# A change to a kernel

A Trainium2 kernel in raw Bass. Each change is traced through the code before it is run; then its result is given, and at the end why.

## The inputs

From the reference program:

~~~python
D_MODEL = 1024
BATCH = 1
SEQ = 512
DEPTH = 2
N_META = 16
BLOCK_Q = 128
MIX_WIDTH = D_MODEL // 2
V_HEAD_DIM = 64
MLA_HEADS = MIX_WIDTH // V_HEAD_DIM
QK_NOPE_DIM = 64
QK_ROPE_DIM = 32
QK_HEAD_DIM = QK_NOPE_DIM + QK_ROPE_DIM
Q_LORA_RANK = 3 * D_MODEL // 8
KV_LORA_RANK = D_MODEL // 4
ROPE_BASE = 10000.0
CONV_WIDTH = MIX_WIDTH
CONV_K = 3
S5_WIDTH = MIX_WIDTH
S5_GROUP = 16
S5_GROUPS = S5_WIDTH // S5_GROUP
S5_STATE = 64
N_BRANCH = 3
D_FF = 128 * ((8 * D_MODEL // 3 + 127) // 128)
ALPHA = (2.0 * DEPTH) ** 0.25
BETA = (8.0 * DEPTH) ** -0.25
LN_EPS = 1e-5
RMS_EPS = 1e-6
IN_SPLITS = (Q_LORA_RANK, KV_LORA_RANK, QK_ROPE_DIM, CONV_WIDTH, CONV_WIDTH, CONV_WIDTH, S5_WIDTH, N_BRANCH * D_MODEL)
D_IN = sum(IN_SPLITS)
kernel_name = "hybrid_mla_shortconv_s5_deepnorm_macaron"
~~~

The reference program's inputs, by name, type and shape:

~~~text
x: float32 [1, 512, 1024]
meta: float32 [16, 1024]
ffn1_w_gate: float32 [2, 1024, 2816]
ffn1_w_up: float32 [2, 1024, 2816]
ffn1_w_down: float32 [2, 2816, 1024]
ln1_g: float32 [2, 1024]
ln1_b: float32 [2, 1024]
w_in: float32 [2, 1024, 5792]
mla_q_norm_g: float32 [2, 384]
mla_w_uq: float32 [2, 384, 768]
mla_kv_norm_g: float32 [2, 256]
mla_w_ukv: float32 [2, 256, 1024]
mla_w_o: float32 [2, 512, 1024]
conv_w: float32 [2, 3, 512]
conv_b: float32 [2, 512]
conv_w_out: float32 [2, 512, 1024]
s5_a_re: float32 [2, 32, 64]
s5_a_im: float32 [2, 32, 64]
s5_log_dt: float32 [2, 32]
s5_b_re: float32 [2, 32, 64, 16]
s5_b_im: float32 [2, 32, 64, 16]
s5_c_re: float32 [2, 32, 16, 64]
s5_c_im: float32 [2, 32, 16, 64]
s5_d: float32 [2, 32, 16]
s5_w_glu: float32 [2, 512, 512]
s5_b_glu: float32 [2, 512]
s5_w_out: float32 [2, 512, 1024]
w_o: float32 [2, 1024, 1024]
ln2_g: float32 [2, 1024]
ln2_b: float32 [2, 1024]
ffn2_w_gate: float32 [2, 1024, 2816]
ffn2_w_up: float32 [2, 1024, 2816]
ffn2_w_down: float32 [2, 2816, 1024]
ln3_g: float32 [2, 1024]
ln3_b: float32 [2, 1024]
~~~

## The kernel

This version passes the check below. Parts that the changes do not touch are left out, as marked.

~~~python
import numpy as np
import concourse.bass as bass
from concourse import mybir
from contextlib import ExitStack
P = 128
D_MODEL, SEQ, DEPTH, N_META = 1024, 512, 2, 16
L = SEQ + N_META
HALF = L // 2
TB = 3
SUM_AT = 272
MIX = D_MODEL // 2
HEADS, NOPE, ROPE, VDIM = 8, 64, 32, 64
# ... lines 13 to 17 left out
ALPHA = (2.0 * DEPTH) ** 0.25
LN_EPS, RMS_EPS = 1e-5, 1e-6
KD, NF, MT = D_MODEL // P, D_FF // P, MIX // P
# ... lines 21 to 25 left out
NQ = len(KT)
# ... lines 27 to 72 left out
PC_LN = 0
PC_QG, PC_KG = 48, 51
PC_CW, PC_CB = 53, 65
PC_GB, PC_D = 69, 73
PC_N = 77
# ... lines 78 to 83 left out
class Span:
    def __init__(self, first, blocks):
# ... lines 86 to 88 left out
        self.halves = [slice(first, first + self.half), slice(first + self.half, L)]
EVERY, OWN = Span(0, TB), Span(N_META, 2)
def stream(l):
    return OWN if l == DEPTH - 1 else EVERY
def norm_span(n):
    return OWN if n >= 3 * DEPTH - 2 else EVERY
# ... lines 95 to 115 left out
def build(nc, t):
# ... lines 117 to 120 left out
    with ctx:
# ... lines 122 to 134 left out
        xh, _ = new("x_hi", [P, KD, L], f32r)
        xhf = xh.bitcast(f32)
        xl, o = new("x_lo", [P, KD, L], f32r)
        xlf = xl.bitcast(f32)
# ... lines 139 to 151 left out
        par, _ = new("par", [P, PC_N])
# ... lines 153 to 214 left out
        ps = ctx.enter_context(nc.psum_tensor("ps", [P, 8, 512], f32))
# ... lines 216 to 236 left out
        x_ready = [sem("x_ready_a"), sem("x_ready_b")]
        z_half = [sem("z_half_a"), sem("z_half_b")]
        half_done, ln_dev, ln_root = sem("half_done"), sem("ln_dev"), sem("ln_root")
        ln_out = [sem("ln_out_a"), sem("ln_out_b")]
# ... lines 241 to 247 left out
        ln_mean, ln_var, ln_scaled, ln_hi = sem("ln_mean"), sem("ln_var"), sem("ln_scaled"), sem("ln_hi")
# ... lines 249 to 287 left out
        def _(sp):
# ... lines 289 to 326 left out
            for l in range(DEPTH):
# ... lines 328 to 349 left out
                            for n in range(2):
                                load(l, c + 1 + n, i * 8, 4 * P,
                                     rows(w_in, l, n * 4 * P, 4, h * P + (C_G + D_MODEL), P), 4)
                        load(l, c + 3, i * 8, MT * P, rows(t["conv_w_out"], l, 0, MT, h * P, P), MT)
                with sp.Fori(0, KD // 2) as i:
                    for b in range(2):
                        for n, (r, w) in enumerate(((2, "s5_w_out"), (0, "mla_w_o"))):
                            c = B_MERGE + 4 * b + 2 * n
                            load(l, c, i * 8, 8 * P,
                                 rows(w_in, l, 0, KD, (i * 2 + b) * P + (C_G + r * D_MODEL), P), KD)
                            load(l, c + 1, i * 8, MT * P, rows(t[w], l, 0, MT, (i * 2 + b) * P, P), MT)
                with sp.Fori(0, KD // 4) as i:
                    for n in range(4):
                        load(l, B_WO + n, i * 4, 8 * P, rows(t["w_o"], l, 0, KD, (i * 4 + n) * P, P), KD)
                ffn(l, B_FFN2, t["ffn2_w_gate"], t["ffn2_w_up"], t["ffn2_w_down"])
            for h, cols in enumerate(OWN.halves):
                t0, t1 = cols.start, cols.stop
                for k in range(KD):
                    sp.wait_ge(ln_out[h], (DEPTH - 1 if h == 0 else 3 * DEPTH - 1) * KD + k + 1)
                    sp.dma_start(t["out"][k * P:(k + 1) * P, t0 - N_META:t1 - N_META], z[:, k, t0:t1]).then_inc(out_written, 16)
            sp.wait_ge(out_written, 32 * KD)
        @block.gpsimd
        def _(pool):
            def split(l, c, it_chunks=0):
                s, n = c % SLOTS, COLS[c % CH]
                pool.wait_ge(w_rounded, l * CH + it_chunks + (c + 1))
                pool.tensor_tensor(w_lo[:, s, 0:n], w_raw[:, c % RAW, 0:n], w_hi[:, s, 0:n].bitcast(f32),
                                   ALU.subtract).then_inc(w_split, 1)
            def ffn(l, b0):
                for part, ((f0, nf), at_) in enumerate(zip(PARTS, PART_AT)):
                    with pool.Fori(1 if part == 0 else 0, nf // 2) as i:
                        for n in range(4):
                            split(l, b0 + at_ + n, i * 4)
                    with pool.Fori(0, KD // 4) as i:
                        for n in range(4):
                            split(l, b0 + at_ + 2 * nf + n, i * 4)
            def root(l, which, h):
                sp = norm_span(l * 3 + which)
                pool.wait_ge(ln_var, (l * 3 + which) * 2 + (h + 1))
                v = tok_root[0:sp.tok, h, 0:sp.blocks]
                pool.tensor_tensor(v, v, minus_half[0:sp.tok, :].to_broadcast([sp.tok, sp.blocks]),
                                   ALU.pow).then_inc(ln_root, 1)
            def norm(l, which, c0):
                root(l, which, 0)
                if l * 3 + which < 3 * DEPTH - 1:
# ... lines 395 to 407 stand in the diff
            for l in range(DEPTH):
                ffn(l, B_FFN1)
                norm(l, 0, B_M1)
                for c in range(B_M1 + SLOTS, B_HEAD):
                    split(l, c)
                for b0 in (B_HEAD, B_MERGE):
                    with pool.Fori(0, 4) as i:
                        for n in range(8):
                            split(l, b0 + n, i * 8)
                for c in range(B_WO, B_FFN2):
                    split(l, c)
                norm(l, 1, B_FFN2)
                ffn(l, B_FFN2)
                norm(l, 2, CH)
        @block.tensor
        def _(pe):
            pe.sem_inc(chunk_done, SLOTS)
            pe.sem_inc(t_done, 2)
            pe.sem_inc(ln_stat, 2)
            pe.sem_inc(ln_wide, 2)
            def split_ready(l, c, it_chunks=0):
                pe.wait_ge(w_split, l * CH + it_chunks + (c + 1 + RAW))
            def rounded(l, c, it_chunks=0):
                pe.wait_ge(w_rounded, l * CH + it_chunks + (c + 1))
            def product(out, c, k0, hi, lo, n_tiles, first, last, m=P, at=0, split=None, halves=(0, 1), behind=(),
                        sp=EVERY):
                s = c % SLOTS
                for n, (w, x) in enumerate(((w_hi, hi), (w_hi, lo), (w_lo, hi))):
                    if 0 < n <= len(behind):
                        behind[n - 1]()
                    if n == 2 and split is not None:
                        split_ready(*split)
                    for k in range(n_tiles):
                        cols = slice((at + k) * m, (at + k + 1) * m)
                        for h in halves:
                            ins = nc.tensor.matmul(out[0:m, h], w[:, s, cols], x[:, k0 + k, sp.halves[h]],
                                                   start=first and k == 0 and n == 0,
                                                   stop=last and k == n_tiles - 1 and n == 2)
                return ins
            def by_tiles(l, outs, c, hi, lo, ready, n0, nk=KD, halves=(0, 1), free=(), at_tile=None, then=None,
                         sp=EVERY, rests_last=False):
                for k in range(nk):
                    if k == at_tile:
                        then()
                    for j, out in enumerate(outs):
# ... lines 453 to 458 left out
                        for n, (w, x) in enumerate(((w_hi, hi), (w_hi, lo), (w_lo, hi))[:2 if rests_last else 3]):
                            if k == 0 and n == 2:
                                split_ready(l, c + j)
                            for h in halves:
                                ins = nc.tensor.matmul(out[:, h], w[:, (c + j) % SLOTS, k * P:(k + 1) * P],
                                                       x[:, k, sp.halves[h]],
                                                       start=k == 0 and n == 0, stop=k == nk - 1 and n == 2)
                        if k == nk - 1 and 1 in halves:
                            ins.then_inc(chunk_done, 1)
                for j, out in enumerate(outs if rests_last else ()):
                    split_ready(l, c + j)
                    for k in range(nk):
                        for h in halves:
                            nc.tensor.matmul(out[:, h], w_lo[:, (c + j) % SLOTS, k * P:(k + 1) * P],
                                             hi[:, k, sp.halves[h]], start=False, stop=k == nk - 1)
            def first_products(l, c, x0, n):
                sp = norm_span(n)
                by_tiles(l, [pair(0, sp), pair(1, sp)], c, xh, xl, x_ready[0], x0, halves=(0,), sp=sp,
# ... lines 477 to 480 left out
                product(pair(2, sp), c + 2, 0, xh, xl, KD, True, True, split=(l, c + 2), halves=(0,), sp=sp, behind=spreads)
                rounded(l, c + 3)
                product(pair(3, sp), c + 3, 0, xh, xl, KD, True, True, split=(l, c + 3), halves=(0,), sp=sp)
                by_tiles(l, [pair(0, sp), pair(1, sp)], c, xh, xl, x_ready[1], x0, halves=(1,), sp=sp)
                for j in (2, 3):
                    product(pair(j, sp), c + j, 0, xh, xl, KD, True, True, halves=(1,), sp=sp).then_inc(chunk_done, 1)
            def sum_over_features(src, out, sp=EVERY, by=ones):
                for h in range(2):
                    ins = nc.tensor.matmul(out[:, h], by[:], src[:, sp.halves[h]], start=True, stop=True)
                return ins
            def layer_norm_first(l, which):
# ... lines 492 to 494 left out
                sp = norm_span(n)
                sum_over_features(about, pair(2, sp), sp, ones_hi).then_inc(ln_stat, 1)
            def layer_norm_sums(n, h):
                pe.wait_ge(ln_sums, n * 3 + (h + 3))
                sp = norm_span(n)
                for src, bank in ((stat[:, 1], 4 + h), (stat[:, 2], 6 + h)):
                    for j in range(sp.blocks):
                        t0 = sp.halves[h].start + j * sp.tok
# ... lines 503 to 505 left out
            def spread(n, h, src, bank):
                sp = norm_span(n)
# ... lines 508 to 518 left out
            def last_tiles(l, which, c, hi, lo, nk):
                n = l * 3 + which
                sp = norm_span(n)
                t0 = takes_at(l, which, (len(PARTS) - 1) * (which != 1))
                for h in range(2):
                    for d in range(WHOLE, KD):
# ... lines 525 to 531 left out
                        for p, (w, x) in enumerate(((w_hi, hi), (w_hi, lo), (w_lo, hi))):
# ... lines 533 to 536 left out
                            for k in range(nk):
                                ins = nc.tensor.matmul(ps[:, bank, 0:sp.half], w[:, s, k * P:(k + 1) * P],
                                                       x[:, k, sp.halves[h]], start=p == 0 and k == 0,
# ... lines 540 to 545 left out
            def ffn(l, b0, w):
                x0 = l * 24 + w * 16
                sp = stream(l) if w else EVERY
                for part, ((f0, nf), at_) in enumerate(zip(PARTS, PART_AT)):
# ... lines 550 to 558 left out
                    with loop(pe, 1 if part == 0 else 0, nf // 2) as i:
                        for j in range(2):
# ... lines 561 to 563 left out
                            product(pair(2 * j, sp), c, 0, xh, xl, KD, True, True, split=(l, c, i * 4), sp=sp).then_inc(chunk_done, 1)
# ... lines 565 to 567 left out
                            product(pair(2 * j + 1, sp), c + 1, 0, xh, xl, KD, True, True, split=(l, c + 1, i * 4), sp=sp).then_inc(chunk_done, 1)
# ... lines 569 to 606 left out
            def m1(l):
                pe.wait_ge(m1_taken, l * (N_M1 - 1) + SLOTS)
                first_products(l, B_M1, l * 24 + 8, l * 3)
                for n in range(SLOTS, N_M1):
# ... lines 611 to 617 left out
                    product(pair(n % 4), c, 0, xh, xl, KD, True, True, split=(l, c)).then_inc(chunk_done, 1)
# ... lines 619 to 636 left out
            def conv(l):
                for n in range(3 * MT):
# ... lines 639 to 650 left out
                    product(pair(CONV_PAIR[n]), c, 0, xh, xl, KD, True, True, split=(l, c)).then_inc(chunk_done, 1)
# ... lines 652 to 716 left out
            def heads(l):
# ... lines 718 to 727 left out
                def gate(i, b, part, k_there=True):
# ... lines 729 to 733 left out
                    ins = product(pair(own_pair(i, b), stream(l)), c, 4 * part, xh, xl, 4, part == 0, part == 1,
# ... lines 735 to 847 left out
            def merge(l):
                with loop(pe, 0, KD // 2) as i:
                    for b in range(2):
                        for r, (yhi, ylo) in enumerate(((sh, sl), (oh, ol))):
# ... lines 852 to 858 left out
                            product(pair(2 * (n % 2), stream(l)), c, 0, xh, xl, KD, True, True, split=(l, c, i * 8),
# ... lines 860 to 879 left out
            for l in range(DEPTH):
# ... lines 881 to 887 left out
                merge(l)
                w_o(l)
                ffn(l, B_FFN2, 1)
            layer_norm_sums(3 * DEPTH - 1, 1)
            spread_mean(3 * DEPTH - 1, 1)
            spread_root(3 * DEPTH - 1, 1)
        @block.scalar
        def _(act):
            def ACTV(out, in_, f=ACT.Copy, **kw):
                return nc.scalar.activation(out, in_, f, **kw)
            def round_ahead(l, c, per4=0, i=None, times=1):
                c += AHEAD
                if l == DEPTH - 1 and c >= CH:
                    return
                if isinstance(i, int):
                    c, i = c + i * per4 * SLOTS, None
                n = max(COLS[c % CH], COLS[(c + (times - 1) * per4 * SLOTS) % CH])
                v, free = l * (CH // RAW) + (c // RAW + 1), l * CH + (c + 1)
                if i is not None:
                    v, free = v + i * (per4 * SLOTS // RAW), free + i * (per4 * SLOTS)
                act.wait_ge(chunk_done, free)
                act.wait_ge(w_loaded[c % RAW], v * 16)
                ACTV(w_hi[:, c % SLOTS, 0:n], w_raw[:, c % RAW, 0:n]).then_inc(w_rounded, 1)
            def square(l, which, k, h=None):
                n = l * 3 + which
                sp = norm_span(n)
                cols = sp.all if h is None else sp.halves[h]
                if h is None:
                    act.wait_ge(ln_dev, n + 1)
                    act.wait_ge(z_taken, takes_at(l, which, (len(PARTS) - 1) * (which != 1)) + (k + 3))
                else:
                    act.wait_ge(z_half[h], n * 4 + (k - 3) + 4 * h)
                if k == 0:
                    ins = ACTV(pair(3, sp), two(z[:, k, cols]), ACT.Square)
                else:
                    ins = ACTV(stat[:, 3 + k % 2, cols], z[:, k, cols], ACT.Square)
                ins.then_inc(ln_square, 1)
            def norm_tile(l, which, k, h):
                n = l * 3 + which
                sp = norm_span(n)
                col = PC_LN + which * 16 + 8 + k
                act.wait_ge(ln_scaled, (n * 2 + h) * KD + (k + 1))
                if h == 0 and n == 3 * DEPTH - 1:
                    return
                if h == 0:
# ... lines 933 to 943 stand in the diff
                if which == 2:
                    if l == DEPTH - 1:
                        act.wait_ge(ln_scaled, (l * 3 + which) * 2 * KD + (k + 1))
                    else:
                        act.wait_ge(x_ready[0], (l * 3 + which + 1) * KD + (k + 1))
                    ACTV(z[:, k, sp.halves[0]], ps[:, 1 + 2 * (k % 2), 0:sp.half], ACT.Identity,
                         bias=par[:, col:col + 1]).then_inc(ln_out[0], 1)
            def layer_norm(l, which, bd):
                round_ahead(l, bd)
                for d in range(1, WHOLE + 1):
                    round_ahead(l, bd + d)
                    square(l, which, d - 1)
                for k in range(4, KD):
                    square(l, which, k, 0)
                square(l, which, 4, 1)
                round_ahead(l, bd + 5)
                square(l, which, 5, 1)
                round_ahead(l, bd + 6)
                for k in range(KD):
                    norm_tile(l, which, k, 0)
                    if k:
                        norm_out(l, which, k - 1)
                    if k in (1, 3):
                        round_ahead(l, bd + {1: 7, 3: 8}[k])
                        square(l, which, {1: 6, 3: 7}[k], 1)
# ... lines 969 to 974 stand in the diff
                    (f0, nf), bu = PARTS[part], b0 + PART_AT[part]
                    c = bu + 2 * j
                    if ahead:
                        round_ahead(l, c, 1, i, nf // 2)
                    if isinstance(i, int):
                        act.wait_ge(chunk_done, done_at(l, c + 4 * i))
                        dst = glf[:, 2 * i + j, sp.all]
                    else:
                        act.wait_ge(chunk_done, done_at(l, c) + i * 4)
                        dst = glf[:, ds(i * 2 + j, 1), sp.all].rearrange("p a t -> p (a t)")
                    ACTV(two(dst), pair(2 * j, sp), ACT.Silu).then_inc(silu_done, 1)
                    round_ahead(l, c + 1, 1, i, nf // 2)
                gate(0, 0, 0, ahead=False)
                if w == 0:
                    act.wait_ge(s5p_in, l * 16 + 16)
                    ACTV(s5p[:, 2], s5p[:, 2], ACT.Exp).then_inc(dt_done, 1)
                gate(0, 0, 1)
                if w == 0:
                    act.wait_ge(trig_in, l + 1)
                    ACTV(s5p[:, 3], s5p[:, 3], ACT.Exp)
                    ACTV(s5p[:, 6], s5p[:, 4], ACT.Sin)
                    ACTV(s5p[:, 7], s5p[:, 4], ACT.Sin, scale=0.5).then_inc(trig_done, 1)
                    act.wait_ge(par_in, l * 16 + 16)
                for part, ((f0, nf), at_) in enumerate(zip(PARTS, PART_AT)):
                    bd = b0 + at_ + 2 * nf
                    with act.Fori(1 if part == 0 else 0, nf // 2) as i:
                        for j in range(2):
                            gate(part, i, j)
                    if w == 0 and part == 1:
                        for d in range(KD):
                            round_ahead(l, bd + d)
                            take_turned(l, d)
                    elif part < len(PARTS) - 1:
                        with act.Fori(0, KD // 4) as i:
                            for d in range(4):
                                round_ahead(l, bd + d, 1, i, KD // 4)
                    else:
                        layer_norm(l, 2 * w, bd)
            def take_turned(l, n):
                act.wait_ge(lf_turned, l * 8 + (n + 1))
                ACTV(lfT[:, n % 2, 4 * (n // 2):4 * (n // 2) + 4],
                     ps[:, 4 + n % 4, :].rearrange("p (q n) -> p q n", q=4)).then_inc(lf_taken, 1)
            def take_toeplitz(l):
                wait_apart(act, k_zero, l + 1)
                for m in range(MT):
                    act.wait_ge(k_ready, l * MT + (m + 1))
                    for q in range(4):
                        r = slice(32 * q, 32 * q + 32)
                        ACTV(K[r, m, :, r], ps[r, 2 + m, 0:TC * 32].rearrange("p (j o) -> p j o", j=TC)).then_inc(k_taken, 1)
            act.sem_inc(silu_done, 2)
            act.sem_inc(gate_sig, 2)
            act.sem_inc(m1_taken, 4)
            act.sem_inc(pt_done, 2)
            x_in = t["x_T"].rearrange("(k p) t -> p k t", p=P)
            for k in range(0, KD, 2):
                act.dma_start(z[:, k:k + 2, HALVES[0]], x_in[:, k:k + 2, HALVES[0]]).then_inc(pair_in[k // 2], 16)
            for n in range(2):
                k = slice(n * KD // 2, (n + 1) * KD // 2)
                act.dma_start(z[:, k, HALVES[1]], x_in[:, k, HALVES[1]]).then_inc(rest_in[n], 16)
            act.wait_ge(ones_set, 1)
            ACTV(tok_tmp[:, 0, 0:1], ones[:, 0:1], ACT.Silu).then_inc(table_set, 1)
            for c in range(2):
                round_ahead(0, c - AHEAD)
            for dst, name in ((ident[:], "c_ident"), (mask[:], "c_mask"), (rope[64:96, :], "c_cos"),
                              (rope[96:128, :], "c_sin"), (rope_sin[96:128, :], "c_sin")):
                act.dma_start(dst, t[name]).then_inc(const_in, 16)
            for c in range(2, SLOTS):
                round_ahead(0, c - AHEAD)
            for l in range(DEPTH):
                if l:
                    act.wait_ge(ln_out[0], l * KD)
                act.wait_ge(x_ready[1], l * 24 + 8)
                act.dma_start(par[:], t["par"][ds(l, 1)].rearrange("a p c -> (a p) c")).then_inc(par_in, 16)
                act.dma_start(s5p[:, 0:3], t["s5_par"][ds(l, 1)].rearrange("a p k c -> (a p) k c")).then_inc(s5p_in, 16)
                for dst, name, done in ((bS[:], "s5_b", b_in), (bcomp[:], "s5_b_own", b_in), (cl[:, 0], "s5_c", c_in)):
                    act.dma_start(dst, t[name][ds(l, 1)].rearrange("a p k c -> (a p) k c")).then_inc(done, 16)
                ffn(l, B_FFN1, 0)
                for n in range(N_M1):
                    c = B_M1 + n
                    if n == MT:
                        wait_apart(act, m1_taken, l * (N_M1 - 1) + (MT + 4))
                        for qg in range(8):
                            act.dma_start(u8[:, qg].rearrange("p m c -> p (m c)"),
                                          ug[GROUP * qg:GROUP * (qg + 1)].rearrange("h s m c -> h s (m c)")
                                          ).then_inc(u_stacked, 16)
                    if n == N_M1 - 1 - AHEAD:
                        act.wait_ge(w_swapped, l * SWAPPED + 32)
                    if n:
                        round_ahead(l, c)
                    if n == N_M1 - 1:
                        break
                    act.wait_ge(chunk_done, done_at(l, c))
                    src = pair(n % 4)
                    if n < MT:
                        for h in range(2):
                            out = ug[:, :, n, h * HC:(h + 1) * HC]
                            ins = ACTV(out, src[:, h].rearrange("p (c s) -> p s c", s=TC))
                        ins.then_inc(m1_taken, 1)
                    elif n < MT + 3:
                        ACTV(two(cqf[:, n - MT]), src).then_inc(m1_taken, 1)
                    else:
                        ACTV(two(kvf[:, n - MT - 3]), src).then_inc(m1_taken, 1)
                act.wait_ge(rms_taken, l + 1)
                ACTV(stat[:, 3:5], stat[:, 3:5], ACT.Sqrt).then_inc(rms_sd, 1)
                for n in range(3 * MT):
                    round_ahead(l, B_CONV + n)
                    if n == 9:
                        take_toeplitz(l)
                for m in range(MT):
                    act.wait_ge(y_taken, l * MT + (m + 1))
                    ACTV(ug[:, :, m], ug[:, :, m], ACT.Gelu_apprx_tanh).then_inc(gelu_done, 1)
                act.wait_ge(kr_done, l + 1)
                for b in range(2):
                    for r0 in (NOPE, NOPE + ROPE):
                        ins = ACTV(kT[r0:r0 + ROPE, b], kr[NOPE:QKD])
                ins.then_inc(kr_set, 1)
                for k in range(2):
                    round_ahead(l, B_V + k)
                for k in range(NQ):
                    act.wait_ge(v_done, l * NQ + (k + 1))
                    ACTV(V[:, k], ps[:, V_BANK[k], :]).then_inc(v_taken, 1)
                for m in range(MT):
# ... lines 1097 to 1102 left out
                    ACTV(two(stat[:, m]), pair(MT - 1 - m), ACT.Sigmoid,
                         bias=par[:, PC_GB + m:PC_GB + m + 1]).then_inc(glu_sig, 1)
                def take_q(i, b):
                    c = B_HEAD + 4 * b
                    act.wait_ge(chunk_done, done_at(l, c) + i * 8)
                    ACTV(two(qT[0:NOPE, b]), pair(q_pair(i, b))[0:NOPE]).then_inc(q_copied, 1)
                def take_k(i):
                    act.wait_ge(chunk_done, done_at(l, B_HEAD + 1) + i * 8)
                    for b in range(2):
                        ACTV(two(kT[0:NOPE, b]), pair(k_pair(i))[NOPE * b:NOPE * (b + 1)]).then_inc(k_copied, 1)
                def take_v(i, b):
                    ACTV(vb[:, b], V[:, :, ds((i * 2 + b) * VDIM, VDIM)]).then_inc(vb_done, 1)
                def take_gate(i, b):
                    act.wait_ge(chunk_done, done_at(l, B_HEAD + 4 * b + 2) + i * 8)
                    act.wait_ge(conv_mul, l * HEADS + i * 2 + b)
                    ACTV(two(stat[:, 0, stream(l).all]), pair(own_pair(i, b), stream(l)), ACT.Tanh,
                         scale=0.5).then_inc(conv_sig, 1)
                def exps(i, b, j):
# ... lines 1121 to 1124 left out
                    col = NQ * b + j
                    src, dst = (ps[0:nq, j % 2, 0:q0 + nq], pr[0:nq, buf, 0:q0 + nq]) if j < NQ - 1 else (
                        pair(0), two(pr[:, buf]))
                    ACTV(dst, src, ACT.Exp, scale=QKD ** -0.5, bias=small[0:nq, 1, col:col + 1],
                         accum_out=small[0:nq, 2, col:col + 1]).then_inc(p_exp, 1)
                def copy_t(i, b, j):
# ... lines 1131 to 1133 left out
                    if j:
                        ACTV(PT[:, 0:j, q0:q0 + P], ps[:, bank, 0:j * P].rearrange("p (k q) -> p k q", q=P))
                    w = min(nq, 32)
                    ACTV(PT[0:EDGE, j, j * P:j * P + EDGE], edge(b, j)[:, w - EDGE:w]).then_inc(pt_done, 1)
                def take_o(i, b):
                    wait_apart(act, pv_done, 2 * (l * HEADS) + i * 4 + 2 * (b + 1))
                    for part in range(2):
                        first, end = PV_AT[part:part + 2]
                        ins = ACTV(olf[64 * b:64 * b + 64, ds(i, 1), first:end].rearrange("p a t -> p (a t)"),
# ... lines 1143 to 1186 left out
                with act.Fori(0, KD // 2) as i:
                    for n in range(4):
# ... lines 1189 to 1192 left out
                        ACTV(two(stat[:, n % 2, stream(l).all]), pair(2 * (n % 2), stream(l)), ACT.Tanh, scale=0.5).then_inc(gate_sig, 1)
# ... lines 1194 to 1197 left out
        def _(dve):
            tt, ts, stt = nc.vector.tensor_tensor, nc.vector.tensor_scalar, nc.vector.scalar_tensor_tensor
            MUL, ADD, SUB = ALU.mult, ALU.add, ALU.subtract
# ... lines 1201 to 1206 left out
            def layer_norm(l, which, st, scale, bd):
                n = l * 3 + which
                sp = norm_span(n)
# ... lines 1210 to 1219 left out
                def take_half(k, h):
# ... lines 1221 to 1224 left out
                    cols = sp.halves[h]
                    ins = stt(z[:, k, cols], ps[:, HALF_BANK[h][k - WHOLE], 0:sp.half], scale, z[:, k, cols], MUL, ADD)
                    follow(ins, z_half[h], n * 4 + (k - 3) + 4 * h)
                    total = ps[:, 4 + h, 0:sp.half]
                    st.done(tt(total if k < KD - 1 else stat[:, 1, cols], total, z[:, k, cols], ADD))
                def add_half_square(k, h, square):
                    cols, total = sp.halves[h], ps[:, 6 + h, 0:sp.half]
                    dve.wait_ge(ln_square, n * 12 + square)
                    return tt(total if k < KD - 1 else stat[:, 2, cols], total, stat[:, 3 + k % 2, cols], ADD)
# ... lines 1234 to 1243 left out
                st.done(ts(pair(2, sp), two(z[:, 0, sp.all]), 1.0, None, MUL))
                if which != 1:
                    take(1)
                add_tile(1)
                for k in (2, 3):
                    take(k)
                    add_tile(k)
                    add_square(k - 1, k)
                add_square(3, 4)
                for k in range(WHOLE, KD):
                    if k > WHOLE:
                        st.done(add_half_square(k - 1, 0, k))
                    take_half(k, 0)
                add_half_square(KD - 1, 0, KD).then_inc(ln_sums, 1)
                take_half(WHOLE, 1)
                def tail(h):
                    cols = sp.halves[h]
                    mean, root = ps[:, 4 + h, 0:sp.half], ps[:, 6 + h, 0:sp.half]
                    scaled = lambda k: z[:, k, cols] if h else ps[:, 1 + 2 * (k % 2), 0:sp.half]
                    sums, squares = (ps[0:sp.tok, b + h, SUM_AT:SUM_AT + sp.blocks] for b in (4, 6))
                    m_, v_, t_ = (v[0:sp.tok, h, 0:sp.blocks] for v in (tok_mean, tok_root, tok_tmp))
                    dve.wait_ge(ln_stat, n * 5 + (4 + 2 * h))
                    follow(ts(m_, sums, 1.0 / D_MODEL, None, MUL), ln_mean, n * 2 + (h + 1))
                    st.done(tt(t_, m_, m_, MUL))
                    dve.wait_ge(ln_stat, n * 5 + (5 + 2 * h))
                    st.done(stt(v_, squares, 1.0 / D_MODEL, t_, MUL, SUB))
                    ts(v_, v_, LN_EPS / ALPHA ** 2, None, ADD).then_inc(ln_var, 1)
                    dve.wait_ge(ln_wide, n * 4 + (2 * h + 3))
                    dev = lambda k: tt(z[:, k, cols], z[:, k, cols], mean, SUB)
                    dev(0)
                    dev(1)
                    st.done(dev(2))
                    if h == 0:
                        st.done(add_half_square(4, 1, 9))
                        take_half(5, 1)
                    dve.wait_ge(ln_wide, n * 4 + (2 * h + 4))
                    m = n * 2 + h
                    for k in range(KD + 1):
                        if k < KD:
                            col = PC_LN + which * 16 + k
                            if h == 0 and k >= 2:
                                if n < 3 * DEPTH - 1:
                                    dve.wait_ge(x_ready[h], (n + 1) * KD + (k - 1))
                                if which == 2:
                                    dve.wait_ge(ln_out[0], l * KD + (k - 1))
# ... lines 1289 to 1295 stand in the diff
                                xhf[:, k - 1, cols], ADD, SUB).then_inc(x_ready[h], 1)
                        if h == 0 and k in (2, 3):
                            st.done(add_half_square(k + 3, 1, k + 8))
                            take_half(k + 4, 1)
                        if h == 0 and k == 4:
                            add_half_square(KD - 1, 1, 12).then_inc(ln_sums, 1)
                tail(0)
                tail(1)
            def layer_norm_shift(sp):
                tt(about[:, sp.all], z[:, 0, sp.all], z[:, 1, sp.all], ADD).then_inc(ln_sums, 1)
            def ffn(l, b0, w, st):
                sp = stream(l) if w else EVERY
                for part, ((f0, nf), at_) in enumerate(zip(PARTS, PART_AT)):
                    bu, bd = b0 + at_, b0 + at_ + 2 * nf
                    t0 = takes_at(l, 2 * w, part)
                    for f in range(nf):
                        n0 = (l * 2 + w) * NF + f0 + f
                        dve.wait_ge(silu_done, n0 + 3)
                        dve.wait_ge(chunk_done, done_at(l, bu + 2 * f + 1))
                        g = two(glf[:, f, sp.all])
                        st.done(tt(g, g, pair(2 * (f % 2) + 1, sp), MUL))
                        st.done(ts(gh[:, f, sp.all], glf[:, f, sp.all], 1.0, None, MUL))
                        tt(gl[:, f, sp.all], glf[:, f, sp.all], ghf[:, f, sp.all], SUB).then_inc(hid_done, 1)
                        if w == 0:
                            tables_beside(l, part, f, st)
                        if w == 1 and part == 0:
                            for k in ((f,), (f, f + 2))[f >= 4]:
                                cols = sp.halves[0]
                                tt(z[:, k, cols], xhf[:, k, cols], xlf[:, k, cols], ADD)
                        if part == len(PARTS) - 1 and f == nf - 2:
                            layer_norm_shift(sp)
                    if part == len(PARTS) - 1:
                        break
                    for d in range(KD):
                        dve.wait_ge(chunk_done, done_at(l, bd + d))
                        ins = stt(two(z[:, d, sp.all]), pair(d % 2, sp), 0.5 / ALPHA, two(z[:, d, sp.all]), MUL, ADD)
                        follow(ins, z_taken, t0 + (d + 3))
                        if w == 0 and part == 0 and d < 6:
                            turn_step(l, d, st)
                        if w == 0 and part == 1 and d in (1, 3, 5):
                            out_step(l, (d + 1) // 2, st)
                layer_norm(l, 2 * w, st, 0.5 / ALPHA, b0 + PART_AT[-1] + 2 * PARTS[-1][1])
            def tables_beside(l, part, f, st):
                if part == 0 and f < 3:
                    (s5_angles, s5_turn, s5_coefficients)[f](l, st)
# ... lines 1341 to 1427 left out
            def turn_step(l, d, st):
                wr, wi = turns
                if d == 0:
                    dve.memset(wr[:, :, 0:1], 1.0)
                    dve.memset(wi[:, :, 0:1], 0.0)
                    for n in range(2):
                        ins = ts(turns[n][:, :, 1], turn[:, n], 1.0, None, MUL)
                    st.done(ins)
                    return
                k = 2 ** (d - 1)
                w = min(k, NC - 1 - k)
                wk = [v[:, :, k:k + 1].to_broadcast([P, PAIRS, w]) for v in turns]
                cmul(st, [v[:, :, k + 1:k + 1 + w] for v in turns], wk[0], wk[1], wr[:, :, 1:1 + w],
                     wi[:, :, 1:1 + w], w)
            def out_step(l, j, st):
                if j == 1:
                    dve.wait_ge(c_in, l * 16 + 16)
                    st.done(ts(cl[:, 0, 1], cl[:, 0, 1], -1.0, None, MUL))
                if j == 4:
                    dve.wait_ge(lf_turned, l * 8 + 8)
                lr, li = (s5lam[:, n].unsqueeze(2).to_broadcast([P, PAIRS, 32]) for n in range(2))
                br, bi = (by_pair(cl[:, j - 1, n]) for n in range(2))
                p4 = [tmp[:, k] for k in range(4)]
                for dst, a, b in zip(p4, (lr, li, lr, li), (br, bi, bi, br)):
                    ins = tt(by_pair(dst), a, b, MUL)
                st.done(ins)
                tt(cl[:, j, 0], p4[0], p4[1], ADD)
                st.done(tt(cl[:, j, 1], p4[2], p4[3], SUB))
                if j == TC - 1:
                    dve.sem_inc(cl_ready, 1)
            def conv_tile(l, m, st):
                n0 = 3 * m
                def there(n):
                    dve.wait_ge(chunk_done, done_at(l, B_CONV + n0 + n))
                    return pair(CONV_PAIR[n0 + n])
                def taken(ins, n):
                    follow(ins, conv_taken, l * 3 * MT + (n0 + n + 1))
                taken(ts(two(stat[:, 0]), there(0), 1.0, None, MUL), 0)
                taken(tt(two(conv_u[:, 2:]), two(stat[:, 0]), there(1), MUL), 1)
                tap = lambda j: par[:, PC_CW + 4 * j + m:PC_CW + 4 * j + m + 1]
                st.done(ts(stat[:, 0], conv_u[:, 2:], tap(2), par[:, PC_CB + m:PC_CB + m + 1], MUL, ADD))
                for j in (1, 0):
                    st.done(stt(stat[:, 0], conv_u[:, j:j + L], tap(j), stat[:, 0], MUL, ADD))
                taken(tt(two(zlf[:, m]), two(stat[:, 0]), there(2), MUL), 2)
                split_tile(st, zh[:, m], zl[:, m], zlf[:, m]).then_inc(conv_done, 1)
            def scan_begin(l, st):
                dve.wait_ge(x_ready[1], l * 24 + 16)
                dve.memset(decays[:, :, 0:1], 0.0)
                ts(decays[:, :, 1:NC], decay[:].unsqueeze(2).to_broadcast([P, PAIRS, NC - 1]), 1.0, None, MUL)
                st.done(dve.memset(X[:, :, :, 0:1].rearrange("p r q c -> p (r q) c"), 0.0))
                N = NC - 1
                t2 = [stat[:, n, 0:4 * N].rearrange("p (q c) -> p q c", q=4) for n in range(2)]
                for m in range(MT):
                    dve.wait_ge(f_ready, l * MT + (m + 1))
                    fr, fi = (ps[:, 2 * m + n, 0:4 * NC].rearrange("p (q c) -> p q c", q=4)[:, :, 0:N] for n in range(2))
                    wr, wi = (v[:, 4 * m:4 * m + 4, 1:NC] for v in turns)
                    gr, gi = (X[:, n, 4 * m:4 * m + 4, 1:NC] for n in range(2))
                    tt(gr, fr, wr, MUL)
                    tt(t2[0], fi, wi, MUL)
                    tt(gi, fi, wr, MUL)
                    follow(tt(t2[1], fr, wi, MUL), f_taken, l * MT + (m + 1))
                    tt(gr, gr, t2[0], ADD)
                    ins = tt(gi, gi, t2[1], SUB)
                    st.done(ins)
            def scan(l, st):
                for n in range(2):
                    y = X[:, n].rearrange("p q c -> p (q c)")
                    ins = nc.vector.tensor_tensor_scan(y, decays[:].rearrange("p q c -> p (q c)"), y, 0.0, MUL, ADD)
                st.done(ins)
            def scan_turned_back(l, m, st):
                a, b, c, d = (back[n // 2][:, n % 2] for n in range(4))
                wr, wi = (v[:, 4 * m:4 * m + 4].rearrange("p q c -> p (q c)") for v in turns)
                yr, yi = (X[:, n, 4 * m:4 * m + 4].rearrange("p q c -> p (q c)") for n in range(2))
                tt(a, yr, wr, MUL)
                tt(b, yi, wi, MUL)
                tt(c, yr, wi, MUL)
                st.done(tt(d, yi, wr, MUL))
                tt(yr, a, b, SUB)
                ins = tt(yi, c, d, ADD)
                if m < MT - 1:
                    st.done(ins)
                else:
                    follow(ins, scan_done, l + 1)
            def latent_sums(l, st):
                for n, (src, k1, m0_) in enumerate(((cqf, 3, MT), (kvf, 2, MT + 3))):
                    for k in range(k1):
                        dve.wait_ge(m1_taken, l * (N_M1 - 1) + (m0_ + k + 5))
                        dst = stat[:, 3 + n] if k == 0 else stat[:, 0]
                        ins = tt(dst, src[:, k], src[:, k], MUL)
                        if k:
                            st.done(ins)
                            ins = tt(stat[:, 3 + n], stat[:, 3 + n], stat[:, 0], ADD)
                        if k < k1 - 1:
                            st.done(ins)
# ... lines 1522 to 1539 left out
            def latent_tiles(l, n, st):
                src, hi, lo, k1, col = ((cqf, cqh, cql, 3, PC_QG), (kvf, kvh3, kvl3, 2, PC_KG))[n]
                for k in range(k1):
                    g = par[:, col + k:col + k + 1]
# ... lines 1544 to 1546 left out
            def s5_outputs(l, st):
                for m in range(MT):
                    dve.wait_ge(y_ready, l * MT + (m + 1))
                    half = lambda ap: ap.rearrange("p (h s) c -> p h s c", h=2)
                    stt(half(ug[:, :, m]), half(ug[:, :, m]), par[:, PC_D + m:PC_D + m + 1],
# ... lines 1552 to 1564 left out
            def heads(l, st):
# ... lines 1566 to 1571 left out
                def row_max(i, b, j):
                    q0, nq = QT[j]
                    col = NQ * b + j
# ... lines 1575 to 1580 left out
                    st.done(nc.vector.tensor_reduce(small[0:nq, 0, col:col + 1], row, ax, ALU.max))
                    ts(small[0:nq, 1, col:col + 1], small[0:nq, 0, col:col + 1], -scale, None,
                       MUL).then_inc(nb_ready, 1)
                def normalise(i, b, j):
                    q0, nq = QT[j]
                    col, buf = NQ * b + j, (NQ * b + j) % 2
                    dve.wait_ge(p_exp, at_head(i, b) * NQ + (j + 1))
                    st.done(nc.vector.reciprocal(small[0:nq, 3, col:col + 1], small[0:nq, 2, col:col + 1]))
                    n = q0 + nq
                    ts(pr[0:nq, buf, 0:n], pr[0:nq, buf, 0:n], small[0:nq, 3, col:col + 1], None,
# ... lines 1591 to 1633 left out
            def merge(l, st):
                sp = stream(l)
                with loop(dve, 0, KD // 2) as i:
                    st.enter(i, 6)
                    for b in range(2):
# ... lines 1639 to 1648 left out
                        tt(flat(z), flat(xhf), flat(xlf), ADD)
# ... lines 1650 to 1662 left out
            for h in range(2):
                for k in range(KD):
# ... lines 1665 to 1668 left out
                    ts(xh[:, k, HALVES[h]], z[:, k, HALVES[h]], 1.0, None, MUL).then_inc(first_hi, 1)
                    dve.wait_ge(first_hi, h * KD + k + 1)
                    tt(xl[:, k, HALVES[h]], z[:, k, HALVES[h]], xhf[:, k, HALVES[h]], SUB).then_inc(x_ready[h], 1)
            dve.wait_ge(const_in, 16 * 5)
            for l in range(DEPTH):
# ... lines 1674 to 1703 left out
def _layout(inp):
    a = {n: np.ascontiguousarray(inp[n]) for n in _WEIGHTS}
    a["x_T"] = np.ascontiguousarray(np.concatenate([inp["meta"], inp["x"][0]], 0).T)
    tiles = lambda v: v.reshape(DEPTH, -1, P).transpose(0, 2, 1)
    cols = []
    for n in ("ln1", "ln2", "ln3"):
        cols += [tiles(inp[n + "_g"]), tiles(inp[n + "_b"])]
    cols += [tiles(inp["mla_q_norm_g"]), tiles(inp["mla_kv_norm_g"])]
    cols += [tiles(inp["conv_w"][:, j]) for j in range(CONV_K)] + [tiles(inp["conv_b"])]
    cols += [tiles(inp["s5_b_glu"]), tiles(inp["s5_d"].reshape(DEPTH, MIX))]
    a["par"] = np.ascontiguousarray(np.concatenate(cols, 2))
    def states(v):
        return v.reshape(DEPTH, PAIRS, 2, STATE).transpose(0, 2, 3, 1).reshape(DEPTH, P, PAIRS)
    log_dt = np.broadcast_to(inp["s5_log_dt"][:, :, None], (DEPTH, GROUPS, STATE))
    a["s5_par"] = np.ascontiguousarray(np.stack([states(v) for v in
                                                 (inp["s5_a_re"], inp["s5_a_im"], log_dt)], 2))
    def b_states(v):
        v = v.reshape(DEPTH, PAIRS, 2, STATE, GROUP)
        out = np.zeros((DEPTH, 2, STATE, PAIRS, 2, GROUP), v.dtype)
        for g in range(2):
            out[:, g, :, :, g] = v[:, :, g].transpose(0, 2, 1, 3)
        return out.reshape(DEPTH, P, PAIRS * 2 * GROUP)
    def b_own(v):
        return v.reshape(DEPTH, PAIRS, 2, STATE, GROUP).transpose(0, 2, 3, 1, 4).reshape(DEPTH, P, PAIRS * GROUP)
# ... lines 1728 to 1750 left out
~~~

## The check

Each version is built for the chip and then run in the instruction-level simulator with its race detector on. The run must end, and the outputs must be finite and agree with the reference within bounds. A version can fail by a data race, a semaphore race, a deadlock, NaN or inf, wrong values, a read of memory that it has not written, or a refusal by the build. The simulator fills memory that was never written with NaN and refuses most reads of bytes that still belong to an earlier tile. The race detector takes semaphore waits and drains, with what follows from them, as order. Queue order serves between TensorE's matmuls and transposes, except in the row-tile case below; on another engine it does not order a compute instruction's write after an earlier compute instruction's read, whatever the distance. It also counts as data races, when nothing orders them, two engines on one PSUM bank and 32-partition quadrant, reads included; two matmuls from different row tiles of one tiling mode into one bank and quadrant; and two Pool instructions in which different Q7 cores both read or both write the same 16 partitions, the cores being counted from each operand's start partition. A wait on an engine's compute instruction covers its earlier compute instructions. Most reads of SBUF or PSUM bytes last written under another tensor's name are refused, padding included.

## Change 1, to the kernel above

~~~diff
--- before.py
+++ after.py
@@ -395,13 +395,6 @@
                     for n in range(SLOTS):
                         split(l, c0 + n)
                 root(l, which, 1)
-                if l * 3 + which == 3 * DEPTH - 1:
-                    return
-                cols = norm_span(l * 3 + which).halves[1]
-                for k in range(KD):
-                    pool.wait_ge(ln_hi, ((l * 3 + which) * 2 + 1) * KD + (k + 1))
-                    pool.tensor_tensor(xl[:, k, cols], z[:, k, cols], xhf[:, k, cols],
-                                       ALU.subtract).then_inc(x_ready[1], 1)
             pool.sem_inc(w_split, RAW)
             for c in range(SLOTS):
                 split(0, c)
@@ -933,11 +926,16 @@
                     ACTV(xh[:, k, sp.halves[0]], ps[:, 1 + 2 * (k % 2), 0:sp.half], ACT.Identity,
                          bias=par[:, col:col + 1]).then_inc(ln_hi, 1)
                     return
-                ACTV(z[:, k, sp.halves[1]], z[:, k, sp.halves[1]], ACT.Identity, bias=par[:, col:col + 1]).then_inc(ln_out[1], 1)
+                cols = sp.halves[1]
                 if n == 3 * DEPTH - 1:
+                    ACTV(z[:, k, cols], z[:, k, cols], ACT.Identity, bias=par[:, col:col + 1]).then_inc(ln_out[1], 1)
                     return
-                act.wait_ge(ln_out[1], n * KD + (k + 1))
-                ACTV(xh[:, k, sp.halves[1]], z[:, k, sp.halves[1]]).then_inc(ln_hi, 1)
+                ACTV(xh[:, k, cols], z[:, k, cols], ACT.Identity, bias=par[:, col:col + 1]).then_inc(ln_hi, 1)
+            def shifted(l, which, k):
+                n = l * 3 + which
+                cols, col = norm_span(n).halves[1], PC_LN + which * 16 + 8 + k
+                act.wait_ge(x_ready[1], (n + 1) * KD + (k + 1))
+                ACTV(z[:, k, cols], z[:, k, cols], ACT.Identity, bias=par[:, col:col + 1]).then_inc(ln_out[1], 1)
             def norm_out(l, which, k):
                 col = PC_LN + which * 16 + 8 + k
                 sp = norm_span(l * 3 + which)
@@ -969,6 +967,10 @@
                 norm_out(l, which, KD - 1)
                 for k in range(KD):
                     norm_tile(l, which, k, 1)
+                    if k and l * 3 + which < 3 * DEPTH - 1:
+                        shifted(l, which, k - 1)
+                if l * 3 + which < 3 * DEPTH - 1:
+                    shifted(l, which, KD - 1)
             def ffn(l, b0, w):
                 sp = stream(l) if w else EVERY
                 def gate(part, i, j, ahead=True):
@@ -1289,7 +1291,7 @@
                             stt(scaled(k), z[:, k, cols], par[:, col:col + 1], root, MUL, MUL).then_inc(ln_scaled, 1)
                         if k + 3 < KD:
                             st.done(dev(k + 3))
-                        if k and h == 0 and n < 3 * DEPTH - 1:
+                        if k and n < 3 * DEPTH - 1:
                             dve.wait_ge(ln_hi, m * KD + k)
                             col = PC_LN + which * 16 + k - 1
                             stt(xl[:, k - 1, cols], scaled(k - 1), par[:, col + 8:col + 9],
~~~

### Trace

1. The hunks in order.
- Pool `norm`: the half-1 block that waited `ln_hi`, wrote `xl[:, k, cols]` and raised `x_ready[1]` is removed.
- ACT `norm_tile`, half 1: below the last norm, `xh` is written straight from `z` plus bias and raises `ln_hi`. The `z` write with `ln_out[1]` moves to `shifted`, which waits `x_ready[1]`.
- ACT `layer_norm`: `shifted(k - 1)` follows each `norm_tile(k, 1)` with k > 0, and `shifted(KD - 1)` comes last.
- DVE `tail`: the `xl` instruction, with its `ln_hi` wait and `x_ready[h]` increment, now runs for h = 1 as well.

2. Do the counts on `ln_hi` and `x_ready[1]` still meet? Each norm n < 5 raises `ln_hi` 8 times per half. DVE waits `m * KD + k` with `m = n * 2 + h`. For n = 0, h = 1 that is 9 at k = 1, 12 at k = 4 and 16 at k = 8, matching ACT's ninth, twelfth and sixteenth increments. `x_ready[1]` starts with 8 from the initial DVE loop. Norm 0 raises it to 9..16, and `shifted` waits `(n + 1) * KD + (k + 1)`, that is 9 for k = 0 and 16 for k = 7. For n = 2 the range is 25..32. All increments now come from DVE in order, so no second producer can meet a wait. The counts agree.

3. Can ACT and DVE wait on each other for ever? DVE iteration 0 issues `scaled(0)`. Iteration 1 issues `scaled(1)`, then waits for `ln_hi` from `norm_tile(0)`. ACT issues `norm_tile(0)`, then `norm_tile(1)`, which needs only `scaled(1)`, then `shifted(0)`, which needs DVE's `xl(0)` of iteration 1. In the middle, at k = 4, `xl(3)` needs `norm_tile(3)`, and `shifted(3)` comes after `norm_tile(4)`, whose `scaled(4)` DVE issues before `xl(3)`. At k = 8 DVE issues only `xl(7)`, whose `xh` exists after `norm_tile(7)`; `shifted(7)` follows. Neither side waits on a later instruction of the other, so there is no cycle.

4. Are the new operands legal and written? For h = 1, `scaled(k - 1)` is `z[:, k - 1, cols]`. The `stt` takes SBUF z, the [P, 1] bias and `xhf`, and writes `xl`, also SBUF, all 128 partitions from partition 0. At most one input may come from PSUM, as the Trainium skill's PSUM page says; here there is none. The scaled `z` was written by DVE, ACT waited its `ln_scaled` before `norm_tile`, and DVE waits `ln_hi`, so the read of `z` is ordered through ACT as well. The bias is `col + 8` with `col = PC_LN + which * 16 + k - 1`, the same column ACT uses for tile k - 1.

5. Is `xl` the correct low part? ACT forms z + bias into f32r `xh`; DVE forms (z + bias) - `xhf` before `shifted` adds the bias in place. `shifted(k)` waits for `x_ready[1]` covering that tile, so the bias is not added twice. Values hold.

6. Does a later reader see half 1 of `z` too early, since `x_ready[1]` no longer implies the shift? After norm 2, DVE's first read of `z` in the next `ffn` is the down-product `stt`, behind `dve.wait_ge(silu_done, n0 + 3)`. With the initial 2, that requires a new Silu, which ACT issues after every `shifted`. A wait on an ACT compute instruction covers its earlier compute instructions. For `which == 1`, part 0 rewrites only `sp.halves[0]`, and the same `silu_done` wait comes first. The merge's `tt(flat(z), flat(xhf), flat(xlf), ADD)` is in partly omitted code, but follows much later ACT products. This closes for `z` on the printed lines.

7. What of the old readers of `xl` half 1? DVE reaches these writes after `ln_wide` from PE's spread instructions, which lie behind PE's products reading the earlier `xl`. The half-0 writes of `xl` sit behind the same kind of wait. No new unordered TensorE read appears.

8. `shifted` also reads `par`, through `bias=par[:, col:col + 1]`. When is `par` next written? At the head of layer l = 1 ACT executes:
`act.wait_ge(ln_out[0], l * KD)`, `act.wait_ge(x_ready[1], l * 24 + 8)`, then `act.dma_start(par[:], t["par"][ds(l, 1)]...)`.
The thresholds are `ln_out[0]` >= 8 and `x_ready[1]` >= 32. The DMA replaces all 77 columns, including those of ln3's bias: `PC_LN + 32 + 8 + k`, columns 40..47.

9. Did the old code order those reads? Yes. The eighth half-1 `z` shift read column 47 and raised `ln_out[1]`; ACT waited it, wrote `xh`, raised `ln_hi`; Pool waited that and raised `x_ready[1]` to 32. Reaching 32 therefore implied that every half-1 bias read was complete.

10. Does it still? The 32nd increment is DVE's `xl(7)` at k = 8, which waits `ln_hi` of `norm_tile(7, 1)`. On ACT the tail order is `norm_tile(7)`, `shifted(6)`, `shifted(7)`. Both `shifted` calls come after the instruction that `ln_hi` reports. `shifted(7)` itself waits for 32 before it starts. The DMA's guard is thus met at the same value that merely releases the last bias read.

11. Could `ln_out[0]` >= 8 cover it? It is raised by `norm_out(l, 2, k)` for half 0; the last of those is issued before the h = 1 loop. It covers nothing in `shifted(6)` or `shifted(7)`.

12. Does ACT's own queue order the DMA behind the activation? The activation goes to the engine's datapath, while the DMA is issued by the sequencer and carried by the DMA engines. The Trainium skill's PSUM page, on engine versus sequencer instructions, states that the sequencer waits for prior instructions to be dispatched, not to complete. The check likewise does not let queue order place a write after an earlier read on this engine. No printed wait on `ln_out[1]` lies on ACT any more; `act.wait_ge(ln_out[1], n * KD + (k + 1))` was removed and nothing replaced it.

13. Might an intervening line supply order? `layer_norm` ends at `shifted(l, which, KD - 1)`, and ACT's `ffn` ends at `layer_norm(l, 2 * w, bd)`. The loop tail in lines 1194 to 1197 is left out, so its exact text cannot be checked. The loop head shows only the two waits above, and neither covers the reads.

14. Weighing: counts, values, operands and progress close, as do `z`, `xh` and `xl`. The fault that remains is at the change from layer 0 to layer 1: the DMA overwriting `par` columns 46 and 47 is not ordered after the ACT reads of those columns in `shifted(6)` and `shifted(7)`. The missing order does not depend on timing, so the race detector should report a data race on `par` before any output is compared.

Verdict before the run: it fails with a data race (chance of passing: 8 in 100).

### Result

The version failed with a data race.

~~~text
RaceCondition: Single-core race (core 0)
WRITE(s5_decays_95) without proper synchronization with prior op WRITE(ln_in_78) which is Activation instruction #158, but this WRITE is only synchronized with Activation instructions through #157.
Prior Instruction I-18442 : ACT Activation wait:S[x_ready_b]>=15 out=[dt.float32@ln_in_78_set+3432:[[4224, 128], [1, 264]]] in=[dt.float32@ln_in_78_set+3432:[[4224, 128], [1, 264]], dt.float32@par_63_set+14:[[77, 128], [1, 1]], 1, 0] func=ActivationFunctionType.Identity  update:S[ln_out_b]++1
Current Instruction I-21971 : DVE Memset wait:S[x_ready_b]>=16 out=[dt.float32@s5_decays_95_set:[[1056, 128], [66, 16]]] mode=Const constant=0 
~~~

## Trying a fix

The message names another race than step 14. The prior instruction waits `x_ready_b` >= 15, writes `ln_in` at 3432 = 6 * 528 + 264 and reads `par` column 14: it is `shifted(0, 0, 6)`. The current one is the `decays` memset in `scan_begin`, behind `x_ready[1]` >= 16. The two tensors overlap. Count 16 follows `norm_tile(7, 1)`, before `shifted(6)` and `shifted(7)`, so moving the shift there set the race off. Norm 0's half 0 of `z` is never shifted, and `merge` likely rebuilds both halves from `xhf` and `xlf`. Dropping the shift for `which == 0` therefore protects every overlay, where one wait in `scan_begin` protects only that reader. The counts must remain. The same slip at the `par` reload needs 24 increments of `ln_out[1]` per layer.

~~~diff
--- before.py
+++ after.py
@@ -936,4 +936,7 @@
                 cols, col = norm_span(n).halves[1], PC_LN + which * 16 + 8 + k
                 act.wait_ge(x_ready[1], (n + 1) * KD + (k + 1))
+                if which == 0:
+                    act.sem_inc(ln_out[1], 1)
+                    return
                 ACTV(z[:, k, cols], z[:, k, cols], ACT.Identity, bias=par[:, col:col + 1]).then_inc(ln_out[1], 1)
             def norm_out(l, which, k):
@@ -1046,4 +1049,5 @@
                 if l:
                     act.wait_ge(ln_out[0], l * KD)
+                    act.wait_ge(ln_out[1], l * 3 * KD)
                 act.wait_ge(x_ready[1], l * 24 + 8)
                 act.dma_start(par[:], t["par"][ds(l, 1)].rearrange("a p c -> (a p) c")).then_inc(par_in, 16)
~~~

For `which == 0` the last uses of `z` are the `xh` and `xl` instructions, both covered by `x_ready[1]` at 16, so the overlay is ordered. `ln_out[1]` still gains 8 per norm: 24 before the reload of `par`, and 40 before the output waits from 41. The risk is a left-out reader of norm 0's shifted `z`, or of `z` after norms 1 and 2. The printed `merge` line and the `silu_done` waits make both unlikely. Chance of passing: 83 in 100.

The patched version passed the check.

The run confirms that the two edits together clear the reported race and keep the outputs within bounds; the patched version was not run on a chip. It cures the fault by removing a write of `z` that no printed line reads before `merge`, and gives up that shifted copy for `which == 0`. The `merge` reading rested on the left-out definition of `flat`. The wait before the `par` reload was not tested alone, so its need is not proven by a run. The text of the try calls the access in `scan_begin` a reader; it is the `decays` memset, a write, and a wait there would also hold back DVE's later instructions.

## Why change 1 failed

The rule that decides is the message's own: a wait covers an engine only up to the instruction on it that was waited for, directly or through another engine. Here DVE raised count 16 after waiting for `ln_hi` of `norm_tile(7, 1)`, so ACT is covered up to that instruction and no further. Before the change, ACT's wait on `ln_out[1]` stood ahead of `ln_hi`, so Pool's increments of `x_ready[1]` carried the finished shifts. A chip would be exposed too: the Trainium skill's overview calls unsynchronised engines on one memory a real hazard, and a late shift could overwrite `decays`.

The trace in hindsight. The trace named a different victim of the right cause: steps 9 and 10 found that `x_ready[1]` no longer implies that the shifts are done, but applied it to the `par` DMA.

Step 6, "This closes for `z` on the printed lines", looked only at accesses under the name `z`, and that is not enough: `scan_begin` waits 16, met before `shifted(6)` need finish, and its memset overwrites bytes of `z`. The wait is printed; the aliasing is not. Step 14 drops the limit to printed lines, and its claim that `z` closes is false. Its sentence that the fault that remains is at the change from layer 0 to layer 1 misses the earlier race at norm 0, and the report it expected on `par` came on `decays` and `ln_in` instead.

The `par` race follows from the printed code, unless a left-out line orders it, but it was not reported. The patched version closes it with `act.wait_ge(ln_out[1], l * 3 * KD)`, which is 24 for l = 1, eight for each of three norms; `act.sem_inc(ln_out[1], 1)` keeps that count where the shift is dropped. Step 13 rested partly on left-out lines.

To carry over. When a semaphore's increment moves to a producer that no longer follows some work, list every wait on that semaphore, in all engines and at every threshold, and ask which reads or writes it used to cover, including writes to buffers that may reuse the same bytes.
